# A change to a kernel

A Trainium2 kernel in raw Bass. Each change is traced through the code before it is run; then its result is given, and at the end why.

## The inputs

From the reference program:

~~~python
D_MODEL = 1024
BATCH = 1
SEQ = 256
DEPTH = 2
GRID_W = 64
CTX_LEN = 256
N_MIXERS = 2
N_ATTN_LAYERS = (DEPTH + 1) // 2
N_HGRN_LAYERS = DEPTH // 2
EPS = 1e-6
HEAD_DIM = 64
N_HEADS = D_MODEL // HEAD_DIM
N_KV_HEADS = 4
GROUP = N_HEADS // N_KV_HEADS
WINDOW = 128
BLOCK = 128
ROPE_THETA = 10000.0
ATTN_IN_W = (N_HEADS + 2 * N_KV_HEADS) * HEAD_DIM
HG_EXPAND = 128
HG_HEADS = D_MODEL // HG_EXPAND
HG_DK = HG_EXPAND
HG_DV = D_MODEL // HG_HEADS
HG_DF = HG_HEADS * HG_DK
HG_CHUNK = 32
HG_SPLITS = [HG_DF, 2 * HG_DF, 3 * HG_DF, 3 * HG_DF + D_MODEL]
HG_IN_W = 3 * HG_DF + 2 * D_MODEL
D_FF = 2816
CONV_W = 3
DEPTH_2 = 1
DIL_GROUPS = ((128, 1), (512, 4), (2048, 16))
DIL_HEADS = 4
DIL_WIDTH = len(DIL_GROUPS) * DIL_HEADS * HEAD_DIM
DIL_OUT = DIL_HEADS * HEAD_DIM
SWA_Q_HEADS = 16
SWA_KV_HEADS = 2
SWA_REP = SWA_Q_HEADS // SWA_KV_HEADS
SWA_WINDOW = 128
SWA_Q_WIDTH = SWA_Q_HEADS * HEAD_DIM
SWA_KV_WIDTH = SWA_KV_HEADS * HEAD_DIM
ATTN_BLOCK = 128
TOP_K = 4
def setup_inputs(seed=0):
    out = dict(first_inputs(seed))
    for name, value in second_inputs(seed + 1).items():
        if name != "x":
            out[name + "_2"] = value
    return out
def setup_inputs(seed=0):
    import zlib
    import numpy as np
    out = dict(_drawn_inputs(seed))
    spreads = {}
    factors = {'attn_q_gain': 8.0,
     'attn_k_gain': 6.031,
     'attn_sink': 8.0,
     'ffn_conv_b': 3.255,
     'sinks_2': 4.396,
     'b_gate_2': 8.0,
     'b_up_2': 8.0,
     'b_down_2': 6.51,
     'ln2_b_2': 2.842,
     'hgrn_o_gain': 2.685,
     'hgrn_lb_logits': 2.745,
     'router_b_2': 3.153}
    for name, (base, spread) in spreads.items():
        noise = np.random.default_rng([zlib.crc32(name.encode()), seed]).standard_normal(out[name].shape)
        drawn = base * np.exp(spread * noise) if base else spread * noise
        out[name] = __import__('jax').numpy.asarray(drawn.astype(out[name].dtype))
    for name, factor in factors.items():
        out[name] = (out[name] * factor).astype(out[name].dtype)
    return out
~~~

## The kernel

This version passes the check below. Parts that the changes do not touch are left out, as marked.

~~~python
from contextlib import ExitStack
import numpy as np
import concourse.bass as bass
from concourse import mybir
ALU = mybir.AluOpType
ACT = mybir.ActivationFunctionType
AX = mybir.AxisListType.X
F32 = mybir.dt.float32
F32R = mybir.dt.float32r
I32 = mybir.dt.int32
U8 = mybir.dt.uint8
P = 128
D = 1024
KC = D // P
SEQ, CTX = 256, 256
TOK = SEQ + CTX
NT, XT = TOK // P, SEQ // P
HD = 64
FF = 2816
FC = FF // P
# ... lines 21 to 26 stand in the diff
RING = 3
PASSES = -(-SEQ // SLOTS)
ITEMS = E * (PASSES - 1)
# ... lines 30 to 32 left out
def _lay():
    at = 0
    for name, n in (("ident", 128), ("cos", 64), ("sin", 64), ("sel2", 2), ("selb", 256), ("before", 128),
# ... lines 36 to 46 left out
def slopes():
    h = np.arange(1, 29, dtype=np.float32)
    return [float(v) for v in np.exp2(np.float32(-8.0) * h / np.float32(28))]
def query_scales():
    head = np.concatenate([np.arange(16, 28), np.arange(16)])
    scale = np.float32(HD ** -0.5) / np.array(slopes(), np.float32)[head]
    return np.repeat(scale.reshape(14, 2), HD, axis=1).T.astype(np.float32)
def constants():
    c = np.zeros((P, NCONST), np.float32)
    def put(name, v):
        at, n = CONST[name]
        c[:, at:at + n] = np.asarray(v, np.float32).reshape(-1, n) if np.ndim(v) else v
    p = np.arange(P)
    put("ident", np.eye(P))
    inv = (np.float32(10000.0) ** (-np.arange(16, dtype=np.float32) / np.float32(16))).astype(np.float32)
    t = np.arange(SEQ)
    ang = np.stack([(t // 64).astype(np.float32)[:, None] * inv, (t % 64).astype(np.float32)[:, None] * inv], 1)
    for name, f in (("cos", np.cos), ("sin", np.sin)):
        put(name, f(ang.astype(np.float32)).reshape(2, P, 32).transpose(1, 0, 2).reshape(P, 64))
    m = np.zeros((P, 2, 512), np.float32)
    for i in range(2):
        m[:, i, :SEQ] = np.where(np.abs((i * P + p)[:, None] - np.arange(SEQ)) <= 128, 0.0, -1e30)
    put("mask0", m.reshape(P, 1024))
    diff = P + p[:, None] - np.arange(SEQ)
    far = np.float32(1e33)
    d = np.stack([np.where((diff >= 0) & (diff <= lim) & (diff % dil == 0), diff, far)
                  for lim, dil in ((127, 1), (128, 1), (512, 4), (2048, 16))], 1)
    put("diff", -d.reshape(P, 1024))
    q, v = p % 32, np.arange(2)
    put("sel2", (q[:, None] == v).astype(np.float32))
    put("selb", np.repeat((q[:, None] == v).astype(np.float32), P, axis=1))
    put("before", (p[:, None] < p).astype(np.float32))
    put("slot", np.tile(np.arange(SLOTS, dtype=np.float32), (P, 2)))
    put("ones", np.ones((P, P)))
# ... lines 81 to 91 stand in the diff
        def sb(name, shape, dt=F32):
            return ctx.enter_context(nc.sbuf_tensor(name, shape, dt))
        def sem(name):
            return ctx.enter_context(nc.semaphore(name))
        PS = [ctx.enter_context(nc.psum_tensor(f"bank{i}", [P, 512], F32)) for i in range(BANKS)]
        ring_at = -(-nc.sbuf_base // 32) * 32
        ring = sb("ring", [P, RING, UNIT])
        arena_at = -(-nc.sbuf_base // 32) * 32
        arena = sb("arena", [P, 80 * 256])
        xr_at = -(-nc.sbuf_base // 32) * 32
        xr = sb("xr", [P, NT, D])
        hT_at = -(-nc.sbuf_base // 32) * 32
        hT = sb("hT", [P, KC, TOK])
        gb_at = -(-nc.sbuf_base // 32) * 32
        gb = sb("gb", [P, 4, D])
        modp_at = -(-nc.sbuf_base // 32) * 32
        modp = sb("modp", [P, 2, 512])
        xn_at = -(-nc.sbuf_base // 32) * 32
        xn = sb("xn", [P, 2, D])
        spare_at = -(-nc.sbuf_base // 32) * 32
        last_sums = sb("last_sums", [P, 4, TOK])
        rope_at = -(-nc.sbuf_base // 32) * 32
# ... lines 114 to 121 stand in the diff
        modT = sb("modT", [P, 2, 48, 2])
        coef = sb("coef", [P, 2, 2, KC, 2])
        stat = sb("stat", [P, 256])
        last_e = sb("last_e", [P, 4, SEQ])
# ... lines 126 to 134 left out
        ident = C("ident")
        def region(at, *shape):
            n = int(np.prod(shape))
            assert at + n <= 80 * 256, (at, n)
            v = arena[:, at:at + n]
            if len(shape) == 1:
                return v
            names = "abcd"[:len(shape)]
            return v.rearrange(f"p ({' '.join(names)}) -> p {' '.join(names)}",
                               **{k: s for k, s in zip(names, shape)})
# ... lines 145 to 194 left out
        wo1_high = [high_low(f"wo1_high{j}", [P, KC, 256], at) for j, at in enumerate(
# ... lines 196 to 207 left out
        wo2_high = [high_low(f"wo2_high{j}", [P, KC, 256], arena_at + 4 * at)
                    for j, at in enumerate((0, 2048, 4096, 12288))]
# ... lines 210 to 217 left out
        rq = region(0, HG, SEQ)
        rv = region(2048, NT, D)
        rg = region(6144, XT, D)
        rk = region(8192, 4, TOK)
# ... lines 222 to 228 stand in the diff
        ro = region(17920, XT, D)
        aT = region(0, 6, SEQ)
        aK = region(1536, 6, SEQ)
# ... lines 232 to 240 left out
        junk = last_sums[:, 0:2, :].rearrange("p a b -> p (a b)")
# ... lines 242 to 275 left out
        wide = last_sums[:, :, :].rearrange("p a b -> p (a b)")[:, 0:WIDE * E].rearrange("p (j e) -> p j e", e=E)
        acc = xr[:, XT:NT, :]
        assert xn_at == modp_at + 4 * 1024
        NL = len(LEVELS)
        group, reader, nth = {}, [], []
# ... lines 281 to 297 left out
        def col_unit(key, w, lo, n=512):
# ... lines 299 to 322 left out
        ALL, XS = range(NT), range(XT)
# ... lines 324 to 371 left out
        def out2(u):
            tok = slice(u[1] * P, (u[1] + 1) * P)
# ... lines 374 to 380 left out
        rks = {(0, 0): rk, (0, 1): heads4(gb[:, 2:4, :].rearrange("p a b -> p (a b)")),
# ... lines 382 to 391 left out
        QL = [rQ, xn[:, 1, :].rearrange("p (h t) -> p h t", h=4)]
        last_q = C("mask0").rearrange("p (h t) -> p h t", h=4)
        KL = [rK, modp[:, :, :].rearrange("p a b -> p (a b)").rearrange("p (h t) -> p h t", h=4)]
# ... lines 395 to 433 left out
        def plan_ffn(l, T):
# ... lines 435 to 454 left out
        for key in [("hq", 0), *HG_UNITS]:
# ... lines 456 to 462 left out
                    plan_pair("h1", 1)
                add(("hq", 4 * b + i) if name == "hq" else (*key, i), "act")
# ... lines 465 to 474 stand in the diff
                    if 0 <= n < 4:
                        add(("kt", d, b, n), "act")
                for t in XS:
                    add(("ro", d, b, t), "dve" if d else "act")
# ... lines 479 to 528 left out
        for key in unit_no:
# ... lines 530 to 558 left out
        for key, n in unit_no.items():
# ... lines 560 to 565 left out
            else:
                unit_done.append(("psum_ready", group[unit_end[key]] + 1))
# ... lines 568 to 570 left out
        for n, (key, pieces) in enumerate(zip(names, units)):
# ... lines 572 to 581 left out
            if key[0] == "up":
                owner[RING - 1] = ("psum_ready", group[unit_end[key]] + 1)
            if key == HG_UNITS[-1]:
                owner[RING - 1] = ("psum_ready", group[("ro", 1, 0, 1)] + 1)
# ... lines 586 to 589 left out
        psum_ready = sem("psum_ready")
# ... lines 591 to 603 left out
        SEM = {"psum_ready": psum_ready, "units_used": units_used, "w_low": w_low_v}
        freed = {"act": sem("freed_by_act"), "dve": sem("freed_by_dve")}
# ... lines 606 to 616 left out
        sq_ready, sq_used, kd_ready, qrot_ready, qraw_ready = (
            sem("squares_ready"), sem("squares_used"), sem("keys_doubled"), sem("queries_turned"),
            sem("context_queries_ready"))
# ... lines 620 to 625 stand in the diff
        max_ready, p_ready, sum_ready, pt_ready = sem("max_ready"), sem("p_ready"), sem("sum_ready"), sem("pt_ready")
        o_ready = sem("o_ready")
        state_k, kdec_ready, diff_ready, exp_ready, qk_scaled = (
            sem("gate_logs"), sem("kdec_ready"), sem("diff_ready"), sem("exp_ready"), sem("qk_scaled"))
        last_exp, last_scaled = sem("last_exp"), sem("last_scaled")
# ... lines 631 to 654 left out
        def helpers(eng, own, name):
            count, got, last = {}, {}, [-1]
            def do(ins, s=own, n=1):
                count[s.name] = count.get(s.name, 0) + n
                ins.then_inc(s, n)
                eng.wait_ge(s, count[s.name])
            def signal(s):
                count[s.name] = count.get(s.name, 0) + 1
                eng.sem_inc(s, 1)
            def await_next(s, n=1):
                got[s.name] = got.get(s.name, 0) + n
                eng.wait_ge(s, got[s.name])
            def take(key):
                g = group[key]
                assert reader[g] == name and g > last[0], key
                last[0] = g
                eng.wait_ge(psum_ready, g + 1)
                return PS[g % BANKS]
            def pe_past(key):
                eng.wait_ge(psum_ready, group[key] + 1)
            return do, signal, await_next, take, pe_past
# ... lines 676 to 688 left out
        def first_experts(sp):
# ... lines 690 to 695 left out
            sp.wait_ge(psum_ready, group[("wo2", 0, 1)] + 1)
            expert_half(sp, "w_up_2", 0, 1, 0, up_landed[0])
            sp.wait_ge(psum_ready, group[("wo2", 1, 1)] + 1)
            expert_half(sp, "w_up_2", 0, 1, 1, up_landed[0])
            expert_weights(sp, "w_down_2", 0, 2, down_landed[0])
            sp.wait_ge(psum_ready, group[("route",)] + 1)
# ... lines 702 to 733 left out
        def moe_sync(sp):
            sp.wait_ge(psum_ready, group[("pb", 3)] + 1)
# ... lines 736 to 757 left out
        def _(pool):
            def log_differences(d, b, n):
                h = LEVELS[n] if n < NL else P
                ref = h - 1 if d == 0 else h
                v = rbs[d, b][:, :, 0:SEQ].rearrange("p i (n c) -> p i n c", c=2 * h)
                o = EL[n % 2].rearrange("p i (n c) -> p i n c", c=2 * h)
                pool.tensor_tensor(o, v, v[:, :, :, ref:ref + 1].broadcast_to((P, 4, SEQ // (2 * h), 2 * h)),
                                   ALU.subtract).then_inc(diff_ready, 1)
            pool.wait_ge(psum_ready, group[unit_end[HG_UNITS[-1]]] + 1)
            for scan, (d, b) in enumerate((d, b) for d in range(2) for b in range(2)):
                pool.wait_ge(sums_ready, scan + 1)
                for n in range(NL + 1):
                    if n == NL - 1:
                        continue
                    if n == 0 and scan:
                        pool.wait_ge(qk_scaled, (NL + 1) * (scan - 1) + NL - 2)
# ... lines 774 to 779 stand in the diff
                    .then_inc(y_runs_ready, 1)
        @block.sync
        def _(sp):
# ... lines 783 to 792 left out
            def level_masks():
                sp.dma_start(mask_in, a["masks"]).then_inc(masks_landed, 16)
# ... lines 795 to 799 left out
            early = {1: (constants,), 6: (score_masks, level_masks), 7: (gate_biases,)}
            sp.dma_start(cols[:, :], a["cols"]).then_inc(cols_landed, 16)
            tokens()
            for n, pieces in enumerate(units):
                for load in early.get(n, ()):
# ... lines 805 to 809 left out
                if n == unit_no[("w2", 4)]:
                    sp.wait_ge(psum_ready, group[("first2", 1, 1)] + 1)
                    for i, name in enumerate(("ln1_g_2", "ln1_b_2", "ln2_g_2", "ln2_b_2")):
                        sp.dma_start(gb[:, i, :], a[name][0].partition_broadcast(P)).then_inc(ln_landed, 16)
                if n == unit_no[("wo2", 1)]:
                    sp.wait_ge(psum_ready, group[("pa", 3)] + 1)
# ... lines 816 to 825 left out
        def _(pe):
            got = {}
            def await_next(s, n=1):
                got[s.name] = got.get(s.name, 0) + n
                pe.wait_ge(s, got[s.name])
            def bank(key):
                g = group[key]
                if g >= BANKS:
                    pe.wait_ge(freed[reader[g - BANKS]], nth[g - BANKS])
                return PS[g % BANKS]
            closed = [0]
            def close(ins, key):
                assert group[key] == closed[0], (key, group[key], closed[0])
                closed[0] += 1
                ins.then_inc(psum_ready, 1)
# ... lines 841 to 850 left out
            def mm(o, l, r, start, stop):
                return pe.matmul(o, l, r, start=start, stop=stop)
# ... lines 853 to 910 left out
            def ffn(l, T):
# ... lines 912 to 914 left out
                for j in range(FC // 2):
                    for i in range(2):
                        w = w_split[i]
                        for g, (name, low) in enumerate((("gate", w_low), ("val", w_low_v))):
# ... lines 919 to 922 left out
                            for n, (k, part, x) in enumerate(parts):
                                if j == 0 and i == 0 and g == 0 and n % 6 == 0:
                                    pe.wait_ge(x_low, x_before + 2 * T - 4 + k // 2 + 1)
# ... lines 926 to 931 left out
                def down(u, t, h):
                    n, s = min(4, FC - 4 * u), slot_of[unit_no["down", l, u]]
                    ps = bank(("down", l, t, h))
                    for i in range(n):
                        k = 4 * u + i
                        tok, col = slice(t * P, (t + 1) * P), slice(h * 512, (h + 1) * 512)
# ... lines 938 to 1029 left out
            def scores(t, g):
                tok = slice(t * P, (t + 1) * P)
# ... lines 1032 to 1077 left out
            for j, (key, z) in enumerate(HALVES):
# ... lines 1079 to 1086 left out
                if key[0] in ("hq", "hf"):
                    for i in range(2):
                        g, T = (("hq", 4 * key[1] + 2 * z + i), SEQ) if key[0] == "hq" else ((*key, 2 * z + i), TOK)
                        ps = bank(g)
                        for n, (k, wt, x) in enumerate(parts):
                            if j == 0 and i == 0 and n % 6 == 0:
                                pe.wait_ge(hx_low_ready, n // 6 + 1)
                            m = mm(ps[:, 0:T], wt[:, k, i * P:(i + 1) * P], x[:, k, 0:T], n == 0,
                                   n == len(parts) - 1)
                        close(m, g)
                else:
                    for t in (ALL if key[0] == "hv" else XS):
                        ps = bank((*key, t))
                        for n, (k, wt, x) in enumerate(parts):
                            m = mm(ps[:, 256 * z:256 * z + 256], x[:, k, t * P:(t + 1) * P], wt[:, k, :], n == 0,
                                   n == len(parts) - 1)
                        if z:
                            close(m, (*key, t))
# ... lines 1105 to 1108 left out
            def turn_keys(d, b, i):
                ps = bank(("kt", d, b, i))
                for t in range(2):
                    m = pe.transpose(ps[:, t * P:(t + 1) * P], kdec(d, b)[:, i, t * P:(t + 1) * P], ident)
                close(m, ("kt", d, b, i))
            def context_state(d, b, i):
                await_next(kd_turned)
                ps = bank(("st", d, b, i))
                h = 4 * b + i
# ... lines 1118 to 1160 stand in the diff
                    ps = bank(("turn", "o1", t, h))
                    for i in range(4):
                        m = pe.transpose(ps[:, i * P:(i + 1) * P], ro[:, t, (4 * h + i) * P:(4 * h + i + 1) * P], ident)
                    close(m, ("turn", "o1", t, h))
# ... lines 1165 to 1172 left out
            def in2_block(j, i, ps, chunks=range(KC)):
                hi, lo = high2(j), hw_low[:, unit(("w2", j // 2)), :, 256 * (j % 2):256 * (j % 2) + 256]
                parts = [(k, *p) for k in chunks for p in ((hi, x2_high), (hi, x2_low), (lo, x2_high))]
                for n, (k, wt, x) in enumerate(parts):
# ... lines 1177 to 1179 left out
            def in2_values(j, ps):
                hi, lo = high2(j), hw_low[:, unit(("w2", j // 2)), :, 256 * (j % 2):256 * (j % 2) + 256]
                parts = [(k, *p) for k in range(KC) for p in ((hi, x2_high), (hi, x2_low), (lo, x2_high))]
                for t in XS:
                    for i, (k, wt, x) in enumerate(parts):
# ... lines 1185 to 1187 left out
            first = [(j, i, bank(("first2", j, i))) for j in range(2) for i in range(2)]
            for half in range(2):
# ... lines 1190 to 1192 left out
                for j, i, ps in first:
                    pe.wait_ge(w2_low_ready, j + 1)
                    m = in2_block(j, i, ps[:, 0:SEQ], range(4 * half, 4 * half + 4))
                    if half:
                        close(m, ("first2", j, i))
            for j in range(2, G0 - 1):
                pe.wait_ge(w2_low_ready, j + 1)
                ps = bank(("in2", j))
# ... lines 1201 to 1205 left out
                close(m, ("in2", j))
# ... lines 1207 to 1209 left out
            for key, n, hi, lo in ((("in2", j), SEQ, high2(j), keys_low),
                                   (("in2v",), P, values_high, hw_low[:, s, :, 384:512])):
                ps = bank(key)
# ... lines 1213 to 1223 left out
            def scores2(u):
                kind, t, w = u
                n, tok = keys2(u), slice(t * P, (t + 1) * P)
# ... lines 1227 to 1346 left out
            pe.wait_ge(freed["dve"], nth[-1])
# ... lines 1348 to 1467 left out
        def _(act):
            do, signal, await_next, take, pe_past = helpers(act, act_step, "act")
# ... lines 1470 to 1484 left out
            def split_pair(tag, v, l, i, high, high_sem, low_sem):
                tok = slice(v * SEQ, (v + 1) * SEQ)
                for q in range(4):
                    n = lows[low_sem.name] = lows.get(low_sem.name, -1) + 1
                    if q % 2 == 0:
# ... lines 1490 to 1492 left out
                        for c in range(2):
                            k, cut = 2 * q + c, slice(c * SEQ, (c + 1) * SEQ)
# ... lines 1495 to 1584 left out
            for t in ALL:
                v = 0 if t < XT else 1
                tok = slice(t * P, (t + 1) * P)
# ... lines 1588 to 1699 left out
            def take_half(j):
                key, z = HALVES[j]
                if key[0] == "hf":
                    for i in range(2 * z, 2 * z + 2):
                        ps = take((*key, i))
                        do(act.activation(rks[key[1:]][:, i, :], ps[:, :], ACT.Sigmoid), F)
                elif key[0] == "hq":
                    take_queries(4 * key[1] + 2 * z, 4 * key[1] + 2 * z + 2)
                elif z:
                    for t in (ALL if key[0] == "hv" else XS):
                        ps = take((*key, t))
                        cut = (slice(None), t, slice(key[1] * 512, (key[1] + 1) * 512))
                        if key[0] == "hv":
                            do(act.activation(rv[cut], ps[:, :], ACT.Copy), F)
                        else:
                            do(act.activation(rg[cut], ps[:, :], ACT.Silu), F)
                            signal(rg_ready)
            def log_forget(d, b):
                for i in range(4):
                    h = 4 * b + i
                    do(act.activation(rbs[d, b][:, i, :], rks[d, b][:, i, :], ACT.Ln, bias=stat[:, 160 + h:161 + h],
# ... lines 1721 to 1743 left out
            def take_keys(d, b, i):
# ... lines 1745 to 1747 left out
                signal(kd_turned)
            def take_state(d, b, i):
                ps = take(("st", d, b, i))
                do(act.activation(rS[:, i, :], ps[:, 0:P], ACT.Copy), F)
            def take_level(d, b, n):
                if n == NL:
                    ps = take(("lev", d, b, n, 0))
                    do(act.activation(rC[:, :, :], ps[:, :].rearrange("p (i c) -> p i c", i=4), ACT.Copy), F)
                    return
# ... lines 1757 to 1766 stand in the diff
                act.wait_ge(freed["dve"], nth[group["ro", 1, b, t]])
                for i in range(4 * b, 4 * b + 4):
                    do(act.activation(diag[:, t, :], ro[:, t, i * P:(i + 1) * P], ACT.Square,
# ... lines 1770 to 1773 left out
                act.wait_ge(unit_landed[s], count)
                do(act.activation(wo1_high[j][:, :, :], ring_col(s, 256 * z, 256), ACT.Copy), wo1_high_ready)
            def take_readout(d, b):
# ... lines 1777 to 1782 stand in the diff
                for b in range(2):
                    for n in range(NL + 1):
                        h = LEVELS[n] if n < NL else P
                        if (d, b) == (1, 1):
                            if n in (1, 2):
                                head_squares(0, n - 1)
# ... lines 1789 to 1795 stand in the diff
                            await_next(diff_ready)
                            back, seen_half = late_early(EL[n % 2], h, d)
                            do(act.activation(back, back, ACT.Exp))
# ... lines 1799 to 1804 stand in the diff
                            if ended:
                                act.wait_ge(last_scaled, 2 * d + b)
                            do(act.activation(last_e[:, :, :], rbs[d, b][:, :, 0:SEQ], ACT.Exp), last_exp)
# ... lines 1808 to 1812 left out
                            take_keys(d, b, n - 1)
                        if after(d, b) and n == 5:
# ... lines 1815 to 1820 stand in the diff
            head_roots(0)
            for t in XS:
                head_squares(1, t)
            head_roots(1)
            for h in range(2):
                for t in XS:
                    pe_past(("turn", "o1", t, h))
                    do(act.activation(o1_high[:, 4 * h:4 * h + 4, t * P:(t + 1) * P],
                                      PS[group["turn", "o1", t, h] % BANKS][:, :].rearrange("p (k q) -> p k q", k=4),
# ... lines 1830 to 1840 left out
            def split2(j):
                if j == G0 - 1:
                    raw = raw2(j)
                    twice = w2_ring[j % 3][:, :, :].rearrange("p k (g z c) -> p k g z c", g=2, z=2)
                    for g in range(2):
                        do(act.activation(twice[:, :, g, :, :], raw[:, :, 64 * g:64 * g + 64].unsqueeze(2)
                                          .broadcast_to((P, KC, 2, 64)), ACT.Copy))
# ... lines 1848 to 1850 left out
            def take_x2(t, h):
                pe_past(("turn", "x2", t, h))
                do(act.activation(x2_high[:, 4 * h:4 * h + 4, t * P:(t + 1) * P],
                                  PS[group["turn", "x2", t, h] % BANKS][:, :].rearrange("p (k q) -> p k q", k=4),
                                  ACT.Copy), x2_high_ready)
            def leave_x2(t, h):
                take(("turn", "x2", t, h))
                await_next(x2_low_ready)
                signal(F)
# ... lines 1860 to 2025 left out
        def _(dve):
            do, signal, await_next, take, pe_past = helpers(dve, dve_step, "dve")
# ... lines 2028 to 2033 left out
            def split_pair(tag, v, l, i, high, low, high_sem, low_sem):
                tok = slice(v * SEQ, (v + 1) * SEQ)
                for half in range(2):
                    q = 2 * half + 1
                    ps = take(("pair", tag, v, q))
                    for c in range(2):
                        k, cut = 2 * q + c, slice(c * SEQ, (c + 1) * SEQ)
# ... lines 2041 to 2043 left out
                    for q in (2 * half, 2 * half + 1):
                        await_next(high_sem)
                        cut = (slice(None), slice(2 * q, 2 * q + 2), tok)
# ... lines 2047 to 2190 left out
            for t in ALL:
                v = 0 if t < XT else 1
                tok = slice(t * P, (t + 1) * P)
# ... lines 2194 to 2204 left out
            def turned(ps, n, w, t, o, tmp):
# ... lines 2206 to 2213 left out
                for r in range(2):
                    do(TT(halves(tmp)[:, r::2, :, :], swapped[:, r::2, :, :],
                          with_sin[:, r, :, :].unsqueeze(1).broadcast_to((P, heads, 2, 16)), ALU.mult),
                       F if r else dve_step)
            def sum_squares(n, o):
                squares[0] += 1
                sq = sq0[:, (squares[0] - 1) % 2, 0:n].rearrange("p (h c) -> p h c", c=HD)
                do(dve.tensor_reduce(o, sq, AX, ALU.add), sq_used)
# ... lines 2222 to 2224 left out
            for t in ALL:
# ... lines 2226 to 2234 left out
                signal(ss_ready)
# ... lines 2236 to 2241 left out
                for z in range(2):
                    do(TT(double[:, :, z, :], by_head, st.unsqueeze(2).broadcast_to((P, NKV, HD)), ALU.mult),
                       dve_step if z == 0 else F if t >= XT else kd_ready)
                if t >= XT:
                    signal(kd_ready)
            q_half_low(4)
            for b in range(2):
                for t in ALL:
                    st = stat[:, t * NH + 8 * b:t * NH + 8 * b + 8]
                    if t < XT:
                        ps = take(("q", b, t))
                        o = xn[:, 0, t * 512:(t + 1) * 512]
                        if b:
                            pe_past(("qt", 0, t))
# ... lines 2256 to 2260 left out
                        sum_squares(512, st)
                if b == 0:
                    q_half_low(5)
# ... lines 2264 to 2269 stand in the diff
            def out_low(j):
                (key, z) = WO_HALVES[j]
                s = slot_of[unit_no[key]]
# ... lines 2273 to 2275 left out
            for i in range(STEPS):
                if i < len(ATT0):
                    t, g = ATT0[i]
                    st = stat[:, 64 + 24 * (i % 3):88 + 24 * (i % 3)]
                    for r in range(4):
                        if t < XT:
                            ps, mask = take(("score", t, g, r))[:, :], C("mask0", t * 512, TOK)
                        else:
                            key = ("score", t, g, r // 2)
                            ps = take(key) if r % 2 == 0 else PS[group[key] % BANKS]
# ... lines 2286 to 2305 left out
                if i > 1:
                    t, g = ATT0[i - 2]
                    cut = (slice(None), slice(2 * g, 2 * g + 2), slice(t * P, (t + 1) * P))
                    ps = take(("pv", t, g))[:, 0:256].rearrange("p (j q) -> p j q", j=2)
                    await_next(o_high_ready)
                    do(TT(o_low[cut], ps, o_high[cut].bitcast(F32), ALU.subtract), F)
                    signal(o_low_ready)
# ... lines 2313 to 2328 left out
            for t in ALL:
# ... lines 2330 to 2335 left out
                signal(res_ready)
# ... lines 2337 to 2341 left out
            def keys_and_sums(d, b):
                k, sums = rks[d, b], rbs[d, b]
# ... lines 2344 to 2348 left out
                for i in range(4):
                    for lo in (0, SEQ):
                        v = sums[:, i, lo:lo + SEQ]
                        v = v[:, ::-1] if d else v
                        do(dve.tensor_tensor_scan(v, C("ones", 0, 1).broadcast_to((P, SEQ)), v, 0.0, ALU.mult,
# ... lines 2354 to 2364 left out
            for t in XS:
                v = rg[:, t, :].rearrange("p (h c) -> p h c", h=HG)
                do(TT(v, v, ROW("og").unsqueeze(1).broadcast_to((P, HG, P)), ALU.mult))
            pe_past(unit_end[HG_UNITS[-1]])
            def decay_keys(d, b):
                await_next(kexp_ready)
                do(TT(kdec(d, b), kdec(d, b), rks[d, b][:, :, SEQ:TOK], ALU.mult), kdec_ready)
            for v, h, unused in ((QL[0], LEVELS[0], 1), (QL[1], LEVELS[1], 1), (KL[0], LEVELS[0], 0)):
                do(dve.memset(late_early(v, h, 0)[unused], 0.0))
            decay_keys(0, 0)
            def add_readout(d, b):
                for t in XS:
                    ps = take(("ro", d, b, t))
                    o = ro[:, t, b * 512:(b + 1) * 512]
                    do(TT(o, o, ps[:, :], ALU.add), F)
            ended = None
            for d in range(2):
                for b in range(2):
                    kx, qx = rks[d, b][:, :, 0:SEQ], rq[:, 4 * b:4 * b + 4, :]
                    def scale(n):
# ... lines 2385 to 2393 stand in the diff
                                   op1=ALU.mult), qk_scaled)
                            return
# ... lines 2396 to 2409 stand in the diff
                            add_readout(*ended)
                        if n - 1 not in ACT_LEVELS:
                            keep(n - 1)
                        if n == 5:
                            await_next(last_exp)
                            if ended:
                                pe_past(("ro", *ended, 1))
# ... lines 2417 to 2422 stand in the diff
                await_next(head_std)
                v = stat[:, 0:16].rearrange("p (t h) -> p t h", t=2)[:, :, 4 * b:4 * b + 4]
                do(dve.reciprocal(v, v))
                for t in XS:
                    o = ro[:, t, b * 512:(b + 1) * 512]
                    by_head = o.rearrange("p (h c) -> p h c", h=4)
                    do(TT(by_head, by_head, stat[:, t * 8 + 4 * b:t * 8 + 4 * b + 4].unsqueeze(2).broadcast_to((P, 4, P)),
                          ALU.mult))
                    do(TT(o, o, rg[:, t, b * 512:(b + 1) * 512], ALU.mult))
                signal(o_ready)
# ... lines 2433 to 2440 left out
            for h in range(2):
                for t in XS:
                    cut = (slice(None), slice(4 * h, 4 * h + 4), slice(t * P, (t + 1) * P))
                    ps = take(("turn", "o1", t, h))[:, :].rearrange("p (k q) -> p k q", k=4)
                    await_next(o1_high_ready)
                    do(TT(o1_low[cut], ps, o1_high[cut].bitcast(F32), ALU.subtract), F)
                    signal(o1_low_ready)
# ... lines 2448 to 2450 left out
            def rest2(j):
# ... lines 2452 to 2459 left out
                if j == G0 - 1:
                    raw = ring_col(s, 256, 256)
                    twice, low = (v[:, :, :].rearrange("p k (g z c) -> p k g z c", g=2, z=2) for v in (hi, keys_low))
                    for g in range(2):
                        do(TT(low[:, :, g, :, :], raw[:, :, 64 * g:64 * g + 64].unsqueeze(2).broadcast_to((P, KC, 2, 64)),
# ... lines 2465 to 2470 left out
            def finish_x2(t, h):
                gated_add(("down", 1, t, h), h, t, GATE[(1, 1)])
                signal(x2_ready)
            def split_x2(t, h):
                cut = (slice(None), slice(4 * h, 4 * h + 4), slice(t * P, (t + 1) * P))
# ... lines 2476 to 2551 left out
            def merged_low(q):
                cut = (slice(None), slice(2 * q, 2 * q + 2), slice(None))
# ... lines 2554 to 2576 left out
            def mix(t, h, ps, *then):
                cut = (slice(None), t, slice(h * 512, (h + 1) * 512))
# ... lines 2579 to 2585 left out
            def ln_scale(t, g, after):
# ... lines 2587 to 2589 left out
                for h in range(2):
                    cut = slice(h * 512, (h + 1) * 512)
# ... lines 2592 to 2727 left out
def _rows(inputs):
# ... lines 2729 to 2739 left out
    const, masks = constants()
# ... lines 2741 to 2758 left out
~~~

## The check

Each version is built for the chip and then run in the instruction-level simulator with its race detector on. The run must end, and the outputs must be finite and agree with the reference within bounds. A version can fail by a data race, a semaphore race, a deadlock, NaN or inf, wrong values, a read of memory that it has not written, or a refusal by the build. The simulator fills memory that was never written with NaN and refuses most reads of bytes that still belong to an earlier tile.

## Change 1, to the kernel above

~~~diff
--- before.py
+++ after.py
@@ -21,6 +21,8 @@
 NH, NKV = 16, 4
 HG = 8
 LEVELS = [64, 32, 16, 8, 4, 2, 1]
+FINE = LEVELS[2:]
+GROUP32 = 32
 E = 32
 SLOTS = 64
 UNIT = 4096
@@ -81,11 +83,11 @@
     put("eps6", 1e-6)
     put("eps5", 1e-5)
     put("item", np.tile(np.arange(ITEMS + 2, dtype=np.float32), (P, 1)))
-    masks = np.zeros((P, 2, len(LEVELS), P), np.float32)
-    s, tt = p[:, None], p[None, :]
-    for n, h in enumerate(LEVELS):
-        fw = (s // (2 * h) == tt // (2 * h)) & (s % (2 * h) < h) & (tt % (2 * h) >= h)
-        masks[:, 0, n], masks[:, 1, n] = fw, fw.T
+    masks = np.zeros((P, 2, len(FINE), GROUP32), np.float32)
+    s, tt = (p % GROUP32)[:, None], np.arange(GROUP32)[None, :]
+    for n, h in enumerate(FINE):
+        masks[:, 0, n] = (s // (2 * h) == tt // (2 * h)) & (s % (2 * h) < h) & (tt % (2 * h) >= h)
+        masks[:, 1, n] = (s // (2 * h) == tt // (2 * h)) & (s % (2 * h) >= h) & (tt % (2 * h) < h)
     return c, masks.reshape(P, -1)
 def program(nc, a, out):
     with ExitStack() as ctx:
@@ -114,8 +116,9 @@
         rope = sb("rope", [P, 2, 2, XT, HD])
         const_at = -(-nc.sbuf_base // 32) * 32
         const = sb("const", [P, NCONST])
-        mask_in = last_sums[:, :, :].rearrange("p a b -> p (a b)")[:, 0:2 * len(LEVELS) * P]
-        masks = sb("masks", [P, 2 * len(LEVELS) * P], U8)
+        mask_in = last_sums[:, :, :].rearrange("p a b -> p (a b)")[:, 0:2 * len(FINE) * GROUP32]
+        masks = sb("masks", [P, 2 * len(FINE) * GROUP32], U8)
+        ident32 = sb("ident32", [P, GROUP32])
         cols = sb("cols", [P, NCOLS])
         rows = sb("rows", [P, NROWS])
         cT = sb("cT", [P, KC, 32])
@@ -222,7 +225,8 @@
         rE = region(12288, 4, SEQ)
         rQ = region(13312, 4, SEQ)
         rK = region(14336, 4, SEQ)
-        rA = region(15360, 2, 4, P)
+        rAs = [region(15360, 2, 4, P)] * 2
+        rFs = [region(19968, 2 * 4, GROUP32), region(20224, 2 * 4, GROUP32)]
         rC = region(16384, 4, P)
         rS = region(16896, 4, P)
         rD = region(17408, 2, 2, P)
@@ -465,10 +469,12 @@
         def after(d, b):
             return (d, 1) if b == 0 else (1, 0) if d == 0 else None
         ACT_LEVELS = (0, 1, NL)
+        def tiles(n):
+            return XS if n in (0, 1) else [0]
         for d in range(2):
             for b in range(2):
                 for n in range(-1, NL + 1):
-                    for t in ([0] if n == NL else XS):
+                    for t in tiles(n):
                         add(("lev", d, b, n, t), "act" if n in ACT_LEVELS else "dve")
                     if 1 <= n <= 4:
                         add(("st", d, b, n - 1), "act")
@@ -620,6 +626,8 @@
         rinv_ready, o_high_ready, wo_high_ready, wo_low_ready = (
             sem("query_scales_ready"), sem("o_high"), sem("wo_high"), sem("wo_low"))
         o_low_ready, masks_cast = sem("o_low"), sem("level_masks_ready")
+        coarse_zeroed, diagonals_act, diagonals_dve = (
+            sem("coarse_blocks_zeroed"), sem("diagonals_kept_by_act"), sem("diagonals_kept_by_dve"))
         rg_ready, head_sums, head_std, o1_high_ready, o1_low_ready, wo1_high_ready, wo1_low_ready = (
             sem("gates_silu"), sem("head_sums"), sem("head_std"), sem("o1_high"), sem("o1_low"), sem("wo1_high"),
             sem("wo1_low"))
@@ -774,6 +782,10 @@
                     elif scan or n > 1:
                         pool.wait_ge(qk_scaled, (NL + 1) * scan + n - 1)
                     log_differences(d, b, n)
+                    if n == 1 and b == 0:
+                        if d:
+                            pool.wait_ge(psum_ready, group["ro", 0, 1, 1] + 1)
+                        pool.memset(rAs[0][:, :, :, :], 0.0).then_inc(coarse_zeroed, 1)
             for t in XS:
                 pool.wait_ge(y_ready, 2 * t + 2)
                 pool.tensor_copy(y_runs[:, t, :, :], xr[:, t, :].rearrange("p (q c) -> p c q", c=8))\
@@ -1118,43 +1130,53 @@
                 for t in range(2):
                     m = mm(ps[:, 0:P], rD[:, i % 2, t, :], rv[:, XT + t, h * P:(h + 1) * P], t == 0, t == 1)
                 close(m, ("st", d, b, i))
+            def level(d, b, n):
+                if n >= 0:
+                    await_next(qk_scaled)
+                late = 1 - d
+                for t in tiles(n):
+                    key = ("lev", d, b, n, t)
+                    ps = bank(key)
+                    if n in (0, 1, NL):
+                        q, k = (late, 1 - late) if n == NL else (t, t)
+                        for i in range(4):
+                            m = mm(ps[:, i * P:(i + 1) * P], KL[n % 2][:, i, k * P:(k + 1) * P],
+                                   QL[n % 2][:, i, q * P:(q + 1) * P], True, True)
+                    else:
+                        kx, qx = (rks[d, b], rq[:, 4 * b:4 * b + 4, :]) if n < 0 else (KL[n % 2], QL[n % 2])
+                        for j in range(2 * 4):
+                            for z in range(P // GROUP32):
+                                tok = slice(j // 4 * P + z * GROUP32, j // 4 * P + (z + 1) * GROUP32)
+                                m = mm(ps[z * GROUP32:(z + 1) * GROUP32, j * GROUP32:(j + 1) * GROUP32],
+                                       kx[:, j % 4, tok], qx[:, j % 4, tok], True, True)
+                    close(m, key)
+            def readout(scan, d, b):
+                late = 1 - d
+                pe.wait_ge(last_scaled, 2 * d + b + 1)
+                pe.wait_ge(diagonals_act, 2 * (scan + 1))
+                pe.wait_ge(diagonals_dve, 2 * (scan + 1))
+                pe.wait_ge(freed["act"], nth[group["lev", d, b, NL, 0]])
+                for t in XS:
+                    key = ("ro", d, b, t)
+                    ps = bank(key)
+                    for i in range(4):
+                        h = 4 * b + i
+                        o = ps[:, i * P:(i + 1) * P]
+                        mm(o, last_q[:, i, t * P:(t + 1) * P], rS[:, i, :], True, False)
+                        if t == late:
+                            mm(o, rC[:, i, :], rv[:, 1 - late, h * P:(h + 1) * P], False, False)
+                        m = mm(o, rAs[scan % 2][:, t, i, :], rv[:, t, h * P:(h + 1) * P], False, True)
+                    close(m, key)
             for d in range(2):
-                late = 1 - d
                 for b in range(2):
-                    rk = rks[d, b]
                     await_next(kdec_ready)
                     for n in range(-1, NL + 1):
-                        if n >= 0:
-                            await_next(qk_scaled)
-                        for t in ([late] if n == NL else XS):
-                            key = ("lev", d, b, n, 0 if n == NL else t)
-                            ps = bank(key)
-                            for i in range(4):
-                                if n < 0:
-                                    l, r = rk[:, i, t * P:(t + 1) * P], rq[:, 4 * b + i, t * P:(t + 1) * P]
-                                else:
-                                    st = 1 - t if n == NL else t
-                                    l, r = KL[n % 2][:, i, st * P:(st + 1) * P], QL[n % 2][:, i, t * P:(t + 1) * P]
-                                m = mm(ps[:, i * P:(i + 1) * P], l, r, True, True)
-                            close(m, key)
+                        level(d, b, n)
                         if 1 <= n <= 4:
                             context_state(d, b, n - 1)
                         if 0 <= n < 4:
                             turn_keys(d, b, n)
-                    pe.wait_ge(last_scaled, 2 * d + b + 1)
-                    pe.wait_ge(freed["dve"], nth[group["lev", d, b, NL - 1, 1]])
-                    pe.wait_ge(freed["act"], nth[group["lev", d, b, NL, 0]])
-                    for t in XS:
-                        key = ("ro", d, b, t)
-                        ps = bank(key)
-                        for i in range(4):
-                            h = 4 * b + i
-                            o = ps[:, i * P:(i + 1) * P]
-                            mm(o, last_q[:, i, t * P:(t + 1) * P], rS[:, i, :], True, False)
-                            if t == late:
-                                mm(o, rC[:, i, :], rv[:, 1 - late, h * P:(h + 1) * P], False, False)
-                            m = mm(o, rA[:, t, i, :], rv[:, t, h * P:(h + 1) * P], False, True)
-                        close(m, key)
+                    readout(2 * d + b, d, b)
             for h in range(2):
                 await_next(o_ready)
                 for t in XS:
@@ -1757,10 +1779,10 @@
                 h = LEVELS[n]
                 for t in XS:
                     ps = take(("lev", d, b, n, t))[:, :].rearrange("p (i c) -> p i c", i=4)
-                    act.wait_ge(freed["dve"], nth[group["lev", d, b, -1, t]])
+                    act.wait_ge(coarse_zeroed, d + 1)
                     for at in range(0, P, 2 * h):
                         early, late = at + h * d, at + h * (1 - d)
-                        do(act.activation(rA[early:early + h, t, :, late:late + h],
+                        do(act.activation(rAs[b][early:early + h, t, :, late:late + h],
                                           ps[early:early + h, :, late:late + h], ACT.Copy),
                            F if at + 2 * h == P else act_step)
             def head_squares(b, t):
@@ -1777,6 +1799,12 @@
                 for t in XS:
                     ps = take(("ro", d, b, t))
                     do(act.activation(ro[:, t, b * 512:(b + 1) * 512], ps[:, :], ACT.Copy), F)
+            def keep_diagonals(d, b):
+                act.wait_ge(freed["dve"], nth[group["lev", d, b, NL - 1, 0]])
+                for z in range(2):
+                    cut = slice(z * GROUP32, (z + 1) * GROUP32)
+                    do(act.activation(rAs[b][cut, :, :, cut].rearrange("p t i c -> p (t i) c"), rFs[b][cut, :, :],
+                                      ACT.Copy), diagonals_act)
             context_decay(0, 0)
             ended = None
             for d in range(2):
@@ -1789,7 +1817,7 @@
                             if n >= 4:
                                 wo1_part(n - 4)
                         if h == 1:
-                            pe_past(("lev", d, b, n - 2, 1))
+                            pe_past(("lev", d, b, n - 2, 0))
                             le = [late_early(v, h, d)[1] for v in (KL[n % 2], rks[d, b][:, :, 0:SEQ])]
                             do(act.activation(le[0], le[1], ACT.Copy, scale=-1.0), exp_ready)
                         else:
@@ -1799,6 +1827,7 @@
                             do(act.activation(seen_half, seen_half, ACT.Exp, scale=-1.0), exp_ready)
                         if n == 0 and ended:
                             take_level(*ended, NL)
+                            keep_diagonals(*ended)
                         if n == 1 and ended and ended[0] == 0:
                             take_readout(*ended)
                         if n == 3:
@@ -1815,6 +1844,7 @@
                             context_decay(*after(d, b))
                     ended = d, b
             take_level(*ended, NL)
+            keep_diagonals(*ended)
             def head_roots(b):
                 v = stat[:, 0:16].rearrange("p (t h) -> p t h", t=2)[:, :, 4 * b:4 * b + 4]
                 do(act.activation(v, v, ACT.Sqrt, bias=C("eps6")[:, 0:1], scale=1.0 / P), head_std)
@@ -2264,6 +2294,7 @@
             signal(ss_ready)
             dve.wait_ge(masks_landed, 16)
             do(dve.tensor_copy(masks[:, :], mask_in), masks_cast)
+            do(dve.tensor_reduce(ident32[:, :], ident.rearrange("p (g c) -> p c g", c=GROUP32), AX, ALU.add))
             await_next(std_ready)
             do(dve.reciprocal(stat[:, 0:64], stat[:, 0:64]), rinv_ready)
             dve.wait_ge(mask0_landed, 16)
@@ -2385,9 +2416,9 @@
                         h = LEVELS[n] if n < NL else P
                         await_next(exp_ready)
                         if n >= 2:
-                            pe_past(("lev", d, b, n - 2, 1))
+                            pe_past(("lev", d, b, n - 2, tiles(n - 2)[-1]))
                         elif ended:
-                            pe_past(("lev", *ended, NL, 0) if n else ("lev", *ended, NL - 1, 1))
+                            pe_past(("lev", *ended, NL, 0) if n else ("lev", *ended, NL - 1, 0))
                         le = [late_early(v, h, d) for v in (EL[n % 2], QL[n % 2], KL[n % 2], qx, kx)]
                         if h == 1:
                             do(STT(out=le[1][0], in0=le[4][0], scalar=1.0, in1=le[3][0], op0=ALU.subtract,
@@ -2396,14 +2427,18 @@
                         do(TT(le[1][0], le[3][0], le[0][0], ALU.mult))
                         do(TT(le[2][1], le[4][1], le[0][1], ALU.mult), qk_scaled)
                     def keep(n):
-                        for t in XS:
-                            ps = take(("lev", d, b, n, t))[:, :].rearrange("p (i c) -> p i c", i=4)
-                            if n < 0:
-                                do(TT(rA[:, t, :, :], ps, ident.unsqueeze(1).broadcast_to((P, 4, P)), ALU.mult), F)
-                            else:
-                                at = (d * NL + n) * P
-                                m = masks[:, at:at + P].unsqueeze(1).broadcast_to((P, 4, P))
-                                do(dve.copy_predicated(rA[:, t, :, :], m, ps), F)
+                        ps = take(("lev", d, b, n, 0))[:, 0:2 * 4 * GROUP32].rearrange("p (j c) -> p j c", c=GROUP32)
+                        if n < 0:
+                            do(TT(rFs[b], ps, ident32[:, :].unsqueeze(1).broadcast_to((P, 2 * 4, GROUP32)), ALU.mult), F)
+                            return
+                        at = (d * len(FINE) + n - 2) * GROUP32
+                        m = masks[:, at:at + GROUP32].unsqueeze(1).broadcast_to((P, 2 * 4, GROUP32))
+                        do(dve.copy_predicated(rFs[b], m, ps), F)
+                    def keep_diagonals():
+                        for z in range(2, P // GROUP32):
+                            cut = slice(z * GROUP32, (z + 1) * GROUP32)
+                            do(dve.tensor_copy(rAs[b][cut, :, :, cut].rearrange("p t i c -> p (t i) c"), rFs[b][cut, :, :]),
+                               diagonals_dve)
                     for n in range(NL + 1):
                         scale(n)
                         if n == 0 and ended and ended[0]:
@@ -2417,6 +2452,7 @@
                             do(TT(last_q, qx, last_e[:, :, :], ALU.mult), last_scaled)
                         if after(d, b) and n == 6:
                             decay_keys(*after(d, b))
+                    keep_diagonals()
                     ended = d, b
             add_readout(*ended)
             def normed(b):
~~~

### Trace

1. Hunks in order.
- `FINE = LEVELS[2:]` is [16, 8, 4, 2, 1], and `GROUP32 = 32`.
- Host masks shrink from [P,2,7,128] to [P,2,5,32].
- `mask_in` and `masks` become 320 wide. `ident32` [P,32] is new.
- `rA` becomes `rAs` (one buffer listed twice, 15360). `rFs` is two 256-word regions at 19968 and 20224.
- `tiles(n)` gives two groups for levels 0 and 1, otherwise one.
- Three semaphores are added: `coarse_zeroed`, `diagonals_act`, `diagonals_dve`.
- Pool gains a memset of `rAs` once per d.
- PE gets `level` and `readout`. Fine levels are 32x32 products in four column tiles.
- ACT: `take_level` waits on `coarse_zeroed`. `keep_diagonals` copies z = 0, 1. A `pe_past` index changes.
- DVE: `ident32` reduce, `pe_past` indices, `keep` into `rFs`, and `keep_diagonals` for z = 2, 3.

2. Masks. For d=0, row p and column c hold the old forward condition with s = p % 32. Each fine level has 2h at most 32, so its blocks lie inside a 32-group. For d=1 the old matrix was `fw.T`, meaning s late and tt early; the new line has `s % (2h) >= h` and `tt % (2h) < h`. `keep` reads `at = (d*5 + n-2)*32`: d=0, n=2 gives 0; d=1, n=6 gives (5+4)*32 = 288, ending at 320. Agreement holds. The DRAM side of "masks" is declared on left-out lines.

3. `rFs` space. 19968+256 = 20224, and 20224+256 = 20480 = 80*256, so the `region` assertion holds. `ro` ends at 17920+2048 = 19968, so there is no overlap. Could `wo1_high`, written late in scan (1,1), reach the tail? Each part holds 2048 words; reaching past 19968 would mean covering live `ro`. The home of `diag` is on a left-out line and cannot be checked.

4. `ident32`. `ident.rearrange("p (g c) -> p c g", c=32)` summed over g gives 1 where p % 32 == c, which is the group identity. Output is [P,32] from [P,32,4], fp32. Has `ident` landed for DVE? DVE has already done `pe_past(("qt", 0, t))` and taken groups downstream of PE transposes; the constant's own wait is on left-out lines. DVE reads `ident32` later, after the `do` wait on its own write.

5. PE fine level: j=0, z=0 has tok 0:32, out ps[0:32, 0:32]; j=5, z=2 has t=1, tok 192:224, head 1, out ps[64:96, 160:192]; last j=7, z=3 has tok 224:256, out ps[96:128, 224:256]. The lhsT is [128,32], rhs [128,32], so out is [32,32] with keys on partitions. Start partitions 0/32/64/96 are the legal column tiles in the Trainium skill's TensorE page. Does `start=True` thirty-two times in one bank hurt? The skill's PSUM page says it clears only bits, over bank × quadrant; each product is one complete matmul, so no partial sum is lost. All row tiles are the same, so the row-tile collision does not arise. Columns 0:256 are fully written, and `keep` reads exactly 0:256.

6. Coarse and NL levels. For n=7, d=0: late=1, q=1, k=0, matching the old `st = 1 - t`. The key is t=0, as added by `tiles`. Group order: lev, st, kt per n, then ro; PE emits the same, so the `close` assertion holds. Each removed tile-1 group also loses its take in `keep`, so `nth` stays consistent. Bank reuse: groups were only removed, so g-8 is never a later group than before; no new bank stall follows.

7. Which positions of rA get filled? Level 0, d=0 writes [0:64, 64:128]; level 1 writes [0:32, 32:64] and [64:96, 96:128]; diagonals write four 32x32 blocks. The rest must be zero. Memset at b=0 zeroes everything; b=1 rewrites the same blocks, leaving the same zeros. For d=1 the triangle flips, and the memset is repeated.

8. Memset ordering. d=0: it follows Pool's wait on `unit_end[HG_UNITS[-1]]` and `sums_ready`. Earlier tenants of 15360..16384 are partly on left-out lines; half of each of the printed neighbours `rQ` and `rK` is zeroed by DVE memsets after the same `pe_past`. ACT waits `coarse_zeroed, d + 1` before writing. DVE `keep_diagonals` has no direct wait: does anything order it after the memset? ACT passes that wait in `take_level(d, 0, 0)`, which must precede the take of the later `kt` groups, and later `exp_ready` increments reach DVE's `scale`. Ordered transitively.

9. Single rA buffer across b. Does ACT's level 0 of scan 1 overwrite rA while PE still reads it for ro(0,0)? `take(("lev",0,1,0,t))` waits for psum_ready past ro(0,0), closed earlier in PE program order, and matmuls complete in order. The same closes DVE's diagonals, and ACT's `keep_diagonals(*ended)` is issued before the next scan's coarse copies.

10. `rFs` hazards. ACT reads after `freed["dve"]` reaches `nth[lev, NL-1, 0]`, after the last fine keep. Scan 2 rewrites `rFs[0]` after taking lev(1,0,-1), which is beyond ro(0,0), which waited for `diagonals_act` 2. Closed.

11. Counts: each engine adds 2 per scan; PE waits 2, 4, 6, 8. Cycle check at scan 2: Pool issues diff n=0 and n=1, then waits for ro(0,1,1). PE needs `diagonals_act` 4, made by ACT at n=0 of scan 2, after diff n=0 only, and DVE's keep(6) and diagonals of scan 1, already past. ACT's n=1 needs diff n=1, issued before the block. ACT's copy for lev(1,0,0) waits for the memset, which needs only the readout. No cycle. The final scan has its own `keep_diagonals` call.

12. Shapes and legality. `rAs[b][cut, :, :, cut]` rearranged `(t i)` has steps 512 and 128, mergeable as 8 steps of 128; the source is [32,8,32]. Partitions start at 0, 32 on ACT and 64, 96 on DVE, equal on both sides. `copy_predicated` has one PSUM input. The index (t,i) agrees with j = 4t+i. Pool's memset is in SBUF.

13. Changed `pe_past` targets: n=2 uses tile 1 of level 0, n=4 uses tile 0 of level 2, the `h == 1` case uses tile 0 of level 4. Every key exists, and each is the last group reading that parity of KL and QL. The removed wait on lev(-1) guarded DVE's whole-tile seed, which no longer writes rA.

14. Weighing: no printed line yields a fault. The riskiest access is Pool's memset of the shared rA at d=1, closed by `pool.wait_ge(psum_ready, group["ro", 0, 1, 1] + 1)` together with ACT's `coarse_zeroed` wait. Residual doubt lies in unseen tenants of the arena tail. The forecast is a pass.

Verdict before the run: it passes the check (chance of passing: 82 in 100).

### Result

The version passed the check. It also gave the right result on a Trainium2 chip.

## Why change 1 passed

A near version failed with a semaphore race:

~~~text
SemaphoreRace: Activation (I-13151) waits for semaphore $169 diagonal_blocks_kept >= 1, which can be met by DVE (I-16390) (incremented it to 1) and also by Activation (I-13149) (incremented it to 3): on hardware the wait may pass after either.
~~~

From that version to this one:

~~~diff
--- before.py
+++ after.py
@@ -627,5 +627,6 @@
             sem("query_scales_ready"), sem("o_high"), sem("wo_high"), sem("wo_low"))
         o_low_ready, masks_cast = sem("o_low"), sem("level_masks_ready")
-        coarse_zeroed, diagonals_kept = sem("coarse_blocks_zeroed"), sem("diagonal_blocks_kept")
+        coarse_zeroed, diagonals_act, diagonals_dve = (
+            sem("coarse_blocks_zeroed"), sem("diagonals_kept_by_act"), sem("diagonals_kept_by_dve"))
         rg_ready, head_sums, head_std, o1_high_ready, o1_low_ready, wo1_high_ready, wo1_low_ready = (
             sem("gates_silu"), sem("head_sums"), sem("head_std"), sem("o1_high"), sem("o1_low"), sem("wo1_high"),
@@ -773,8 +774,4 @@
             pool.wait_ge(psum_ready, group[unit_end[HG_UNITS[-1]]] + 1)
             for scan, (d, b) in enumerate((d, b) for d in range(2) for b in range(2)):
-                if b == 0:
-                    if d:
-                        pool.wait_ge(psum_ready, group["ro", 0, 1, 1] + 1)
-                    pool.memset(rAs[0][:, :, :, :], 0.0).then_inc(coarse_zeroed, 1)
                 pool.wait_ge(sums_ready, scan + 1)
                 for n in range(NL + 1):
@@ -786,4 +783,8 @@
                         pool.wait_ge(qk_scaled, (NL + 1) * scan + n - 1)
                     log_differences(d, b, n)
+                    if n == 1 and b == 0:
+                        if d:
+                            pool.wait_ge(psum_ready, group["ro", 0, 1, 1] + 1)
+                        pool.memset(rAs[0][:, :, :, :], 0.0).then_inc(coarse_zeroed, 1)
             for t in XS:
                 pool.wait_ge(y_ready, 2 * t + 2)
@@ -1153,5 +1154,6 @@
                 late = 1 - d
                 pe.wait_ge(last_scaled, 2 * d + b + 1)
-                pe.wait_ge(diagonals_kept, 4 * (scan + 1))
+                pe.wait_ge(diagonals_act, 2 * (scan + 1))
+                pe.wait_ge(diagonals_dve, 2 * (scan + 1))
                 pe.wait_ge(freed["act"], nth[group["lev", d, b, NL, 0]])
                 for t in XS:
@@ -1803,5 +1805,5 @@
                     cut = slice(z * GROUP32, (z + 1) * GROUP32)
                     do(act.activation(rAs[b][cut, :, :, cut].rearrange("p t i c -> p (t i) c"), rFs[b][cut, :, :],
-                                      ACT.Copy), diagonals_kept)
+                                      ACT.Copy), diagonals_act)
             context_decay(0, 0)
             ended = None
@@ -2436,6 +2438,6 @@
                         for z in range(2, P // GROUP32):
                             cut = slice(z * GROUP32, (z + 1) * GROUP32)
-                            do(dve.tensor_copy(rAs[b][cut, :, :, cut].rearrange("p t i c -> p (t i) c"), rFs[b][cut, :, :]))
-                            signal(diagonals_kept)
+                            do(dve.tensor_copy(rAs[b][cut, :, :, cut].rearrange("p t i c -> p (t i) c"), rFs[b][cut, :, :]),
+                               diagonals_dve)
                     for n in range(NL + 1):
                         scale(n)
~~~

The easiest place to break is the completion count of the diagonal copies. `do` counts only its own engine's increments and then issues `eng.wait_ge(s, count[s.name])`, so any other engine's increment of the awaited semaphore must be ordered after that wait or after the increments it counts. Here ACT's copies go to `diagonals_act` and DVE's to `diagonals_dve`, two each per scan, and PE waits for both at `2 * (scan + 1)`.

The near version put both engines on `diagonals_kept`. The message shows it: Activation's wait for >= 1 can be met by DVE's increment to 1, while its own brought the value to 3. That wait is likely the one after the first z copy in `keep_diagonals`, and it no longer proves the copy finished. The rule comes from the message and from `do`.

The move of the memset removes a second danger, not run. Before it, Pool at scan 2 waited for `group["ro", 0, 1, 1]` ahead of its n = 0 difference. That readout needs ACT's `keep_diagonals(*ended)` and `take_level(*ended, NL)`, which come after ACT's `await_next(diff_ready)` at n = 0: a cycle. Now both coarse differences are issued first.

The chip run passed for this version. Whether the near version would give wrong numbers on a chip is not run.

The trace in hindsight. The forecast was right. Step 11 decided most: it recounted 2, 4, 6, 8 and followed the scan 2 wait through Pool, PE and ACT, which is the cycle the old memset position would have closed. It gave each engine's count but never asked whether `do` on one engine can be satisfied by another's increment, the fault of the near version.

Step 8's ordering of DVE's diagonals after the memset rests on left-out lines, where ACT calls `take_level`. Steps 2, 3 and 4 name their own left-out lines: the DRAM masks, `diag`, and the constant's wait. The pass settles in the simulator the doubts about the arena tail and the masks' size.

To carry over. When work on one buffer is split between two engines, check that each semaphore awaited by an own-count helper has a single incrementer, or that every other increment is ordered after the wait or after the increments it counts, and that a new wait on an in-order queue stands after whatever its awaited work needs from that queue.
